# A change to a kernel

A Trainium2 kernel in raw Bass. Each change is traced through the code before it is run; then its result is given, and at the end why.

## The inputs

From the reference program:

~~~python
D_MODEL = 1024
BATCH = 1
SEQ = 512
DEPTH = 1
DEC_BATCH = 8
DEC_SEQ = 1
PAST_LEN = 2048
PAGE_SIZE = 128
D_RNN = 1280
RNN_BLOCKS = 16
RNN_BW = D_RNN // RNN_BLOCKS
CONV_W = 4
LRU_C = 8.0
N_HEADS = 16
N_KV = 4
HEAD_DIM = 64
GROUP = N_HEADS // N_KV
WINDOW = 128
ROPE_THETA = 10000.0
Q_W = N_HEADS * HEAD_DIM
KV_W = N_KV * HEAD_DIM
PEER_HEADS = 8
N_KEYS = 128
N_EXPERTS = N_KEYS * N_KEYS
PEER_DK = 256
PEER_DHALF = PEER_DK // 2
PEER_TOPK = 16
PEER_HK = PEER_HEADS * PEER_TOPK
PEER_CHUNK = 64
EPS = 1e-6
NEG = -1e30
IN_SPLITS = [D_RNN, 2 * D_RNN, 2 * D_RNN + Q_W, 2 * D_RNN + Q_W + KV_W,
             2 * D_RNN + Q_W + 2 * KV_W, 2 * D_RNN + Q_W + 2 * KV_W + D_MODEL]
D_IN = 2 * D_RNN + Q_W + 2 * KV_W + 2 * D_MODEL
kernel_name = "hybrid_rglru_swa_peer_decode_step"
~~~

The reference program's inputs, by name, type and shape:

~~~text
x_prompt: float32 [1, 512, 1024]
x_sample: float32 [8, 1, 1024]
state_conv: float32 [1, 8, 3, 1280]
state_rnn: float32 [1, 8, 1280]
cache_win_k: float32 [1, 8, 128, 4, 64]
cache_win_v: float32 [1, 8, 128, 4, 64]
c_prompt: float32 [1, 1024]
c_sample: float32 [8, 1024]
g_norm1: float32 [1, 1024]
g_norm2: float32 [1, 1024]
g_final: float32 [1024]
w_mod: float32 [1, 1024, 6144]
b_mod: float32 [1, 6144]
w_in: float32 [1, 1024, 6144]
conv_w: float32 [1, 4, 1280]
conv_b: float32 [1, 1280]
w_a: float32 [1, 16, 80, 80]
b_a: float32 [1, 1280]
w_i: float32 [1, 16, 80, 80]
b_i: float32 [1, 1280]
lam: float32 [1, 1280]
w_rnn_out: float32 [1, 1280, 1024]
sinks: float32 [1, 16]
w_attn_out: float32 [1, 1024, 1024]
w_out: float32 [1, 1024, 1024]
w_pq: float32 [1, 1024, 2048]
sub_keys: float32 [1, 8, 2, 128, 128]
u_tab: float32 [1, 16384, 1024]
v_tab: float32 [1, 16384, 1024]
~~~

## The kernel

This version passes the check below. Parts that the changes do not touch are left out, as marked.

~~~python
from contextlib import ExitStack
import concourse.bass as bass
from concourse import mybir
F32 = mybir.dt.float32
F32R = mybir.dt.float32r
U32 = mybir.dt.uint32
BF16 = mybir.dt.bfloat16
ALU = mybir.AluOpType
ACT = mybir.ActivationFunctionType
AX = mybir.AxisListType
P = 128
D = 1024
# ... lines 13 to 25 left out
TILES = SEQ // P
# ... lines 27 to 29 left out
PH, NKEYS, TOPK = 8, 128, 16
# ... lines 31 to 33 left out
SLOT = 8
# ... lines 35 to 41 left out
for _name, _w in (("ident", P), ("ones", P), ("mask", 2 * P), ("cos", N), ("sin", N), ("iota", TOPK),
                  ("gsel", NKV), ("turn", P), ("sel16", P), ("selT", P), ("zeros", P)):
# ... lines 44 to 54 left out
CP = CT * P
W = CP + NB
TOK = (CP, W)
# ... lines 58 to 61 left out
for _name, _w in (("ident", P), ("ones", P), ("mask", 2 * P), ("iota", TOPK), ("gsel", NKV), ("turn", P), ("sel16", P),
# ... lines 63 to 72 left out
COST = []
# ... lines 74 to 78 left out
MODS = {"first": [("mod", 0), ("mod", 1)], "second": [("mod", 2), ("mod", 3)] + [("modT", i) for i in range(4)],
        ("xr", 2): [("mod", 4)], ("xr", 4): [("modT", 4)], ("xr", 6): [("mod", 5)], ("xr", 8): [("modT", 5)],
        ("v", CT - 1): [("mod", 6)], ("band", RC - 1): [("modT", 6), ("mod", 7)], ("turn", QK_THEN[-2]): [("modT", 7)],
        "scores": [("mod", 8)], ("o", 0): [("modT", 8), ("mod", 9)], ("o", 1): [("modT", 9)],
        "norm": [("mod", 10), ("mod", 11)], "rows": [("modT", 10), ("modT", 11)]}
def _plan():
    def product(ch, name, i=0, pieces=(), cost=0.0):
        NO[ch, name, i] = len(NO)
        COST.append(cost)
# ... lines 88 to 102 left out
    def chunk(ch):
# ... lines 104 to 112 left out
        for c in QK_FIRST:
            block(ch, "qk", c)
            if last is not None:
                product(ch, "turn", last, (), 0.45)
            last = c
        band(ch, 1)
        for c in QK_THEN:
            block(ch, "qk", c)
            product(ch, "turn", last, (), 0.45)
            mods(ch, ("turn", last))
            last = c
        product(ch, "turn", last, (), 0.45)
# ... lines 125 to 181 left out
SPLIT_NO = {p: n for n, p in enumerate(q for q in PIECES if q[0] == 0 and q[1] in ("gate_r", "gate_a", "attn", "out"))}
NSPLIT, NHI = len(SPLIT_NO), 3
# ... lines 184 to 186 left out
    slot, nth, after, last, count, place = {}, {}, {}, {}, {}, [0, 0]
# ... lines 188 to 200 left out
GROUPS = 2 * HEADS
PARTS = 4
SAMPLE_HEAD = HEADS - PH
SAMPLE_GROUP = 2 * SAMPLE_HEAD
ORDER = list(range(TILES - 1)) + [TILES, TILES - 1]
LAST_GROUP = [2 * PH * (t + 1) - 1 for t in range(TILES - 1)] + [SAMPLE_GROUP, GROUPS]
def _group(g):
    head, part = divmod(g, 2) if g <= SAMPLE_GROUP else (SAMPLE_HEAD + 1 + (g - SAMPLE_GROUP - 1) // 2, (g - SAMPLE_GROUP - 1) % 2)
    return head, part, next(o for o, last in enumerate(LAST_GROUP) if g <= last)
GROUP = [_group(g) for g in range(GROUPS + 1)]
FIRST_GROUP = [next(g for g, (head, _, _) in enumerate(GROUP) if head == h) for h in range(HEADS + 1)]
TURN_NO = [g if g < SAMPLE_GROUP else g - 1 for g in range(GROUPS + 1)]
RANK_FROM = [PARTS * g - 2 * PARTS + 2 * int(h in (1, 2)) for h, g in enumerate(FIRST_GROUP)]
STAGE_AT = [f + 1 if h in (1, 2, CT * PH) else f - 1 for h, f in enumerate(RANK_FROM)]
HALF_WAY = NO[1, "keys", 0] + 1
HALF_QUARTER = PARTS * (2 * PH * CT - 2)
LAST_QUARTER = HALF_QUARTER + 20
U_SLOTS = V_SLOTS = SLOT * (GROUPS + 1)
# ... lines 219 to 225 stand in the diff
    share = [4 + len(slots) for slots in V_AT]
    for (lo, hi), quarters in (((PEER_FROM, HALF_WAY), HALF_QUARTER), ((HALF_WAY, NPRODUCTS), LAST_QUARTER - HALF_QUARTER)):
        total, spent, at = sum(COST[lo:hi]), 0.0, lo
        begun = len(limits) // parts
        gathers = [share[begun + i // parts] for i in range(quarters * parts)]
        for i in range(quarters * parts):
            goal = total * sum(gathers[:i + 1]) / sum(gathers)
            while at < hi and spent + COST[at] / 2 <= goal:
                spent += COST[at]
                at += 1
            limits.append(at)
        limits[-1] = hi
    return limits
def _v_slots():
    quarters, done, k = [], 0, 0
    window = PARTS * 2 * PH * CT
    while done < V_SLOTS:
        early = V_FIRST * max(0, min(k, V_TURN) - V_LAG) + V_SECOND * max(0, min(k, window) - V_TURN)
        before = V_FIRST * (V_TURN - V_LAG) + V_SECOND * (window - V_TURN)
        late = (V_SLOTS - before) * max(0, k - window) / (U_QUARTERS + V_LAG + 1 - window)
        known = SLOT * ((k - V_LAG) // PARTS + 1) if k >= V_LAG else 0
        goal = min(int(early + late), known, V_SLOTS, done + 4)
        quarters.append(list(range(done, goal)))
        done = max(done, goal)
        k += 1
    return quarters
V_AT = _v_slots()
MIDDLE = _limits(2)[0::2]
LIMITS = _limits(2)[1::2]
# ... lines 255 to 261 stand in the diff
V_BEFORE = [max([e for e in range(g) if (e in IN_U_PLACE) == (g in IN_U_PLACE)], default=None) for g in range(GROUPS + 1)]
V_NTH = [sum(1 for e in range(g + 1) if (e in IN_U_PLACE) == (g in IN_U_PLACE)) for g in range(GROUPS + 1)]
BANK_FROM = -(-(LAST_QUARTER + 1 - DOTS_LAG) // PARTS)
BANK_OF = {CT: 1, CT + 1: 0, CT + 2: 1}
BANK_AT = {CT: LAST_QUARTER, CT + 1: LAST_QUARTER + 1, CT + 2: PARTS * (LAST_GROUP[CT] + 1) + DOTS_LAG + 1}
U_FILLS = [len(range(j, U_SLOTS, UPLACES)) for j in range(SLOT)]
U_LAST = [range(j, U_SLOTS, UPLACES)[-1] for j in range(SLOT)]
A_H = 0
A_XC = A_H + 2 * CW
# ... lines 271 to 279 left out
A_TURN = A_SPREAD + NTURN * SLOT * 32
# ... lines 281 to 283 left out
A_END = A_HOT + 2 * TOPK * TOPK
# ... lines 285 to 294 left out
def peer_program(nc, X, Wd, O):
    ctx = ExitStack()
    with ctx:
        def sb(name, shape, dt=F32):
            return ctx.enter_context(nc.sbuf_tensor(name, shape, dt))
        def sem(name):
            return ctx.enter_context(nc.semaphore(name))
        def rounded(name, at, n):
            with ExitStack() as place:
                if at:
                    place.enter_context(nc.sbuf_tensor(name + "_before", [P, at], F32))
                return place.enter_context(nc.sbuf_tensor(name, [P, n], F32R))[:, :].rearrange("p (k n) -> p k n", k=DC)
        h_hi, h_lo, o_hi, o_lo, m_hi, m_lo = [rounded(name, at, DC * CP) for name, at in (
            ("h_hi", A_HHI), ("h_lo", A_HLO), ("o_hi", A_OHI), ("o_lo", A_OLO), ("m_hi", A_MHI), ("m_lo", A_MLO))]
        w_hi = [rounded(f"w_hi{i}", at, D) for i, at in enumerate(A_HI)]
        w_lo = [rounded(f"w_lo{i}", at, D) for i, at in enumerate(
            [A_RING + s * SLOTW for s in range(OWN)] + [A_V + s * SLOTW for s in range(EXTRA)])]
        def packed(name, at, n):
            with ExitStack() as place:
                place.enter_context(nc.sbuf_tensor(name + "_before", [P, at], F32))
                return place.enter_context(nc.sbuf_tensor(name, [P, n], BF16))[:, :]
        onehot, keyx = packed("onehot", A_HOT, 2 * TOPK * TOPK), packed("keyx", A_HOT + TOPK * TOPK, 2 * TOPK * TOPK)
        arena = sb("arena", [P, A_END])
        const = sb("const", [P, NLOCAL])
        par = sb("par", [P, NPAR])
        mod = sb("mod", [P, 6 * DC, NCOND])
        small = sb("small", [P, DC * NCOND + NSTATE])
        v_row = sb("v_row", [P, 4, KVW])
        kprev = sb("kprev", [P, 2, P])
        stat = sb("stat", [P, 2, 5 * G])
# ... lines 325 to 331 stand in the diff
        acc += [ctx.enter_context(nc.psum_tensor(f"acc{i}", [P, 512], F32)) for i in range(1, NACC)]
        turned = ctx.enter_context(nc.psum_tensor("turned", [P, 512], F32))
        y = ctx.enter_context(nc.psum_tensor("y", [P, 2, 512], F32))
        x_rows = nc.dram_tensor("x_rows", (TILES + 1, P, D), F32, kind="Internal").ap()
        key_rows = nc.dram_tensor("key_rows", (TILES, P, 2 * D), F32, kind="Internal").ap()
        key_srows = nc.dram_tensor("key_srows", (NB, 2 * D), F32, kind="Internal").ap()
        def area(a, n, c=None):
            v = arena[:, a:a + n]
            return v if c is None else v.rearrange("p (c n) -> p c n", c=c)
# ... lines 341 to 343 left out
        def prm(name, c=None):
            a, w = PAR_COLS[name]
            return par[:, a:a + w] if c is None else par[:, a:a + w].rearrange("p (c n) -> p c n", c=c)
# ... lines 347 to 358 left out
        ring = [area(at, SLOTW) for at in [A_RING + s * SLOTW for s in range(OWN)] + [A_V + s * SLOTW for s in range(EXTRA)]]
# ... lines 360 to 395 left out
        spread = [area(A_SPREAD + i * SLOT * 32, SLOT * 32) for i in range(NTURN)]
        apart = [area(A_TURN + i * 2 * P, 2 * P) for i in range(2)]
        to_rows = area(A_TURN + 512, SLOT * 32)
        column, sixteenth, to_gather = area(A_TURN + 768, 32), area(A_TURN + 800, 16), area(A_TURN + 816, SLOT)
        stage = [area(A_STAGE + a * 2 * NKEYS, 2 * NKEYS) for a in range(2)]
        cand = area(A_CAND, TOPK * TOPK)
        best = pk[:, 64:96].rearrange("p (s k) -> p s k", s=2)
        fv, fexp = pk[:, 96:112], pk[:, 112:128]
        gs = [pk[:, 144 + 16 * a:160 + 16 * a] for a in range(3)]
        nfv, fsum, frec = pk[:, 288:289], pk[:, 289:290], pk[:, 290:291]
        dots = [pk[:, 8 * q:8 * q + 8] for q in range(2)]
        gl = pk[:, 16:24]
        fstat = pk[:, 24:28]
        w_s = pk[:, 32:40]
        known = pk[:, 296:296 + 2 * SLOT * NWEIGHTS].rearrange("p (g t k) -> p g t k", g=NWEIGHTS, t=2)
        wcol = [known[:, i, 1, :] for i in range(NWEIGHTS)]
# ... lines 412 to 418 stand in the diff
        s_ready = sem("s_ready")
        s_free = [sem(f"s_free{i}") for i in range(NACC)]
        s_d, s_a = sem("s_d"), sem("s_a")
        s_sig0, s_cond = sem("s_sig0"), sem("s_cond")
        s_h = sem("s_h")
        s_sq = sem("s_sq")
        s_hi, s_lo, s_hhi, s_hlo, s_ohi, s_olo = [sem(n) for n in ("s_hi", "s_lo", "s_hhi", "s_hlo", "s_ohi", "s_olo")]
        s_tap, s_cv, s_conv = sem("s_tap"), sem("s_cv"), sem("s_conv")
        s_elam, s_lam = sem("s_elam"), sem("s_lam")
        s_tanh, s_decay, s_var, s_root = sem("s_tanh"), sem("s_decay"), sem("s_var"), sem("s_root")
        s_gates, s_state = sem("s_gates"), sem("s_state")
        s_kz, s_rot, s_keyz = sem("s_kz"), sem("s_rot"), sem("s_keyz")
        s_hg = sem("s_hg")
        s_sm, s_exp, s_prob = sem("s_sm"), sem("s_exp"), sem("s_prob")
        s_sv, s_smax, s_sa, s_o = sem("s_sv"), sem("s_smax"), sem("s_sa"), sem("s_o")
        s_stale = sem("s_stale")
        s_mg, s_x1 = sem("s_mg"), sem("s_x1")
        s_sp = [sem(f"s_sp{i}") for i in range(NSPILL)]
        s_st = sem("s_st")
        s_stage = [sem(f"s_stage{i}") for i in range(2)]
        s_top, s_fv, s_fexp, s_idx, s_gs = sem("s_top"), sem("s_fv"), sem("s_fexp"), sem("s_idx"), sem("s_gs")
        s_keyi, s_keyx, s_nfv, s_names = sem("s_keyi"), sem("s_keyx"), sem("s_nfv"), sem("s_names")
        s_sw, s_stores = sem("s_sw"), sem("s_stores")
        s_sidx, s_idxread = sem("s_sidx"), sem("s_idxread")
        s_u = [sem(f"s_u{j}") for j in range(UPLACES)]
        s_vt = [sem(f"s_vt{j}") for j in range(SLOT)]
# ... lines 445 to 450 stand in the diff
        s_yfree, s_x2, s_rms, s_fin, s_store = sem("s_yfree"), sem("s_x2"), sem("s_rms"), sem("s_fin"), sem("s_store")
        s_passed = sem("s_passed")
        def await_product(eng, ch, name, i=0):
            n = NO[ch, name, i]
            eng.wait_ge(s_ready, n + 1)
            return acc[n % NACC]
        def release(ins, ch, name, i=0):
            ins.then_inc(s_free[NO[ch, name, i] % NACC], 1)
# ... lines 459 to 477 left out
            for pair in range(PH // 2):
                for t in range(CT + ch):
                    SPILL_NO[ch, "keys", (CT + ch) * pair + t] = len(SPILL_NO)
        A_SPILLS = sum(1 for key in SPILL_NO if key[0] == 0)
        class Course:
            def __init__(self, steps):
                self.steps = steps
                self.at = -1
            def until(self, limit):
                while self.at < limit:
                    self.at = next(self.steps, NPRODUCTS)
        def fresh(g):
            head, part, _ = GROUP[g]
            old = [e for e in range(g) if 2 * GROUP[e][0] + GROUP[e][1] == 2 * head + part - NWEIGHTS]
            return (2 * head + part) % NWEIGHTS, TURN_NO[old[0]] + 1 if old else 0
        block = ctx.enter_context(nc.Block())
        @block.sync
        def _(sp):
            order = list(PIECES)
            loaded = [0]
            stored = [0]
            def load(p):
# ... lines 500 to 503 left out
                if name in ("band", "rnn"):
                    src = Wd[name][i]
                elif name == "v":
                    src = Wd[name][0][:, i * D:(i + 1) * D]
                elif name == "keys":
                    src = Wd[name][i // 2][:, i % 2 * 512:i % 2 * 512 + 512]
                else:
                    src = Wd[name][i // 2][:, i % 2 * D:(i % 2 + 1) * D]
                sp.dma_start(ring[s][:, 0:PIECE_COLS.get(name, D)], src).then_inc(s_w[s], 16)
# ... lines 513 to 528 left out
            def dense():
                sp.dma_start(small[:, 0:DC * NCOND], X["cT"]).then_inc(s_c, 16)
                load_until((0, "mod", 3))
                sp.dma_start(xT[:, :, 0:CP], X["xT"].rearrange("p (c n) -> p c n", c=DC)[:, :, 0:CP]).then_inc(s_x, 16)
                sp.dma_start(par[:, :], X["par"]).then_inc(s_par, 16)
                a, b = CONST_COLS["ident"][0], LOCAL_COLS["ident"][0]
                sp.dma_start(const[:, b:b + 2 * P], X["const"][:, a:a + 2 * P]).then_inc(s_const, 16)
                load_until((0, "mod", 15))
                a, b = CONST_COLS["mask"][0], LOCAL_COLS["mask"][0]
                sp.dma_start(const[:, b:b + 2 * P], X["const"][:, a:a + 2 * P]).then_inc(s_const2, 16)
                a, b, w = CONST_COLS["iota"][0], LOCAL_COLS["iota"][0], TOPK + NKV + 3 * P
                sp.dma_start(const[:, b:b + w], X["const"][:, a:a + w]).then_inc(s_const2, 16)
                sp.dma_start(states[:, RC * 3:RC * 27], X["conv_state"]).then_inc(s_conv0, 16)
                for name in ("cos", "sin"):
                    a, b = CONST_COLS[name][0], LOCAL_COLS[name][0]
                    sp.dma_start(const[:, b:b + CP], X["const"][:, a:a + CP]).then_inc(s_cs, 16)
                for ch in range(2):
                    yield from load_while(NO[ch, "s", 0])
                    if ch == 0:
                        sp.dma_start(O["win_k"], X["keep_k"]).then_inc(s_st, 16)
                        sp.dma_start(O["win_v"], X["keep_v"]).then_inc(s_st, 16)
                    else:
# ... lines 551 to 562 left out
                        sp.dma_start(area(A_CACHE, 2048), X["caches"][:, 0:2048]).then_inc(s_kc, 16)
# ... lines 564 to 566 left out
                        sp.dma_start(area(A_CACHE, 2048), X["caches"][:, 2048:4096]).then_inc(s_vc, 16)
# ... lines 568 to 570 left out
                    n, at = TOK[ch], ch * CP
                    sp.dma_start(x1[:, :, 0:n], X["xT"].rearrange("p (c n) -> p c n", c=DC)[:, :, at:at + n]).then_inc(s_xres, 16)
                    yield from load_while(NO[ch, "out", DC - 1] + 1)
                    if ch == 0:
                        yield NO[ch, "out", DC - 1]
                        await_product(sp, ch, "out", DC - 1)
                        sp.dma_start(xT, X["xT"].rearrange("p (c n) -> p c n", c=DC)[:, :, CP:N]).then_inc(s_x, 16)
                        sp.wait_ge(s_rot, RC)
                        for name in ("cos", "sin"):
                            a, b = CONST_COLS[name][0], LOCAL_COLS[name][0]
                            sp.dma_start(const[:, b:b + W], X["const"][:, a + CP:a + N]).then_inc(s_cs, 16)
# ... lines 582 to 624 left out
            def store_tile(tile):
                sp.wait_ge(s_fin, ORDER.index(tile) + 1)
# ... lines 627 to 632 left out
            for k in range(QUARTERS + 8):
                if k == 4:
                    sp.dma_start(gfin, X["gfin"]).then_inc(s_gfin, 16)
                if k < len(LIMITS):
                    course.until(LIMITS[k])
                if k in STAGE_AT[1:]:
                    load_stage(STAGE_AT.index(k, 1))
                if k == RANK_FROM[SAMPLE_HEAD] + 5:
                    sp.wait_ge(s_idx, SAMPLE_HEAD + 1)
                    for e in range(2):
                        sp.dma_start(eidx_s[e:P:2, :], eidx[SAMPLE_HEAD % NINDEX][0:PH * NB, SLOT * e:SLOT * e + SLOT]).then_inc(s_sidx, 16)
# ... lines 644 to 660 left out
        def _(pe):
# ... lines 662 to 710 left out
            def sum_early(k):
                pe.wait_ge(s_sq, DC + k + 1)
                return pe.matmul(turned[:, 0:CP], ones, squares2[:, k, 0:CP], start=(k == 0), stop=(k == DC - 1), skip_group_check=True)
# ... lines 714 to 727 left out
            def turned_rows(ch, c):
                a, n = take(ch, "turn", c), TOK[ch]
# ... lines 730 to 732 left out
                pe.matmul(a[:, 0:n], cst("turn"), qk[:, c, 0:n], start=True, stop=True).then_inc(s_ready, 1)
# ... lines 734 to 804 left out
            def token_rows(ch, name, src):
                for i in range(2 * (CT + ch)):
# ... lines 807 to 810 left out
                    for k in range(4):
                        mm = pe.transpose(a[0:rows, k * P:(k + 1) * P], src[:, 4 * h + k, t * P:t * P + rows], ident)
# ... lines 813 to 834 left out
            def chunk(ch):
# ... lines 836 to 847 left out
                for c in QK_FIRST:
                    yield NO[ch, "qk", c]
                    project(ch, "qk", c, hT)
                    if last is not None:
# ... lines 852 to 854 left out
                for c in QK_THEN:
# ... lines 856 to 858 left out
                    yield from modulations(ch, ("turn", last))
                    last = c
                yield NO[ch, "turn", last]
# ... lines 862 to 959 left out
                for h in range(2):
# ... lines 961 to 964 left out
                    for k in range(4):
# ... lines 966 to 968 left out
                        else:
                            mm = pe.matmul(a[:, k * P:(k + 1) * P], gain[:, 0:1].to_broadcast([P, P]), ident, start=True, stop=True)
                    mm.then_inc(s_ready, 1)
            def dense():
                pe.wait_ge(s_cond, 2)
                yield from modulations(0, "first")
                yield NO[0, "norm", 0]
                first_norm(0)
# ... lines 977 to 992 stand in the diff
                pe.wait_ge(s_spread, g + 1)
                if first and o:
                    pe.wait_ge(s_yfree, o)
                rows_v, landed = (u_row, s_u) if g in IN_U_PLACE else (vt_row, s_vt)
                for j in range(QUAD * a, QUAD * a + QUAD):
                    pe.wait_ge(landed[j], 16 * (V_NTH[g] + (U_FILLS[j] if g in IN_U_PLACE else 0)))
                for h in range(2):
                    for q in range(QUAD):
                        j = QUAD * a + q
                        rows = slice(32 * q, 32 * q + 32) if g != SAMPLE_GROUP else slice(0, 32)
                        mm = pe.matmul(y[rows, h, :], spread[g % NTURN][:, 32 * j:32 * j + 32], rows_v[j][:, h * 512:(h + 1) * 512],
                                       start=first and (g != SAMPLE_GROUP or q == 0), stop=True, skip_group_check=True)
                mm.then_inc(s_vrd, 1)
            course = Course(dense())
            course.until(PEER_FROM)
            for k in range(QUARTERS):
                if k < len(LIMITS):
                    course.until(MIDDLE[k])
                if SUMS_LAG <= k < len(V_AT) + SUMS_LAG:
                    for s in V_AT[k - SUMS_LAG]:
                        if s % QUAD == QUAD - 1:
# ... lines 1014 to 1019 stand in the diff
        def _(act):
            mine = [0]
            def link(ins):
                mine[0] += 1
                ins.then_inc(s_a, 1)
                act.wait_ge(s_a, mine[0])
            eps = prm("eps")
            def take(ch, name, i=0):
                return await_product(act, ch, name, i)
            def modulations(ch, place):
                for what, i in MODS.get(place, ()) if ch == 0 else ():
                    if what == "mod":
                        yield NO[0, "mod", i]
                        a = take(0, "mod", i)
                        release(act.copy(mrow[i], a[:, 0:P]), 0, "mod", i)
# ... lines 1035 to 1039 left out
            def round_piece(n):
                p = next(q for q in SPLIT_NO if SPLIT_NO[q] == n)
                src = await_piece(act, p)
                if n >= NHI:
                    before = next(q for q in SPLIT_NO if SPLIT_NO[q] == n - NHI)
                    await_product(act, *before)
                act.copy(w_hi[n % NHI], src[:, 0:D].rearrange("p (k n) -> p k n", k=DC)).then_inc(s_hi, 1)
            def root(ch, which):
                n = TOK[ch]
                a = take(ch, "norm", which)
                if ch == 0 and which:
                    a = turned
# ... lines 1052 to 1073 left out
            def query(ch, c):
                a, n = take(ch, "qk", c), TOK[ch]
                release(act.copy(qk[:, c, 0:n], a[:, 0:n]), ch, "qk", c)
# ... lines 1077 to 1083 left out
            def att_copies(ch, i):
                if i >= 2:
                    await_product(act, ch, "o", i - 2)
                for kb in range(0 if ch or i >= NKV else 1, 2):
                    yield NO[ch, "t", 2 * i + kb]
                    a = take(ch, "t", 2 * i + kb)
                    release(act.copy(probsT[i % 2][:, kb, :], a[:, :]), ch, "t", 2 * i + kb)
# ... lines 1091 to 1103 left out
            def sample_stage(n):
# ... lines 1105 to 1112 left out
                elif n == 2:
                    release(act.copy(sp_pT, a[:, 0:P]), 1, "sample", 2)
            def spill_rows(ch, name, i, rows=P):
# ... lines 1116 to 1119 left out
                release(act.copy(spill[k % NSPILL][0:rows, :], a[0:rows, :]), ch, name, i)
            def chunk(ch):
                n = TOK[ch]
                cw, cb = prm("convw", CONV), prm("convb")
                for c in range(RC):
# ... lines 1125 to 1130 left out
                    link(act.copy(xwin[c % 3][:, 0:3], st_conv[:, c, :]))
                    release(act.copy(xwin[c % 3][:, 3:3 + n], a[:, 0:n]), ch, "xr", c)
# ... lines 1133 to 1136 left out
                for t in range(CT + ch):
                    yield NO[ch, "v", t]
                    a, rows = take(ch, "v", t), rows_of(t)
                    release(act.copy(v_row[0:rows, v_slot(ch, t), :], a[0:rows, 0:KVW]), ch, "v", t)
# ... lines 1141 to 1144 left out
                else:
                    act.wait_ge(s_h, DC)
                    for k in range(DC):
                        act.copy(h_hi[:, k, :], hT[:, k, 0:CP]).then_inc(s_hhi, 1)
# ... lines 1149 to 1159 left out
                for i, c in enumerate(QK_THEN):
# ... lines 1161 to 1164 left out
                    yield from modulations(ch, ("turn", last))
# ... lines 1166 to 1185 left out
                for c in range(DC):
                    yield NO[ch, "gate_r", c]
                    merge_gate(ch, "gate_r", c)
                    if ch == 0:
                        round_piece(c + NHI)
                        if c == 2:
                            act.wait_ge(s_o, 1)
                            for k in range(DC):
                                act.copy(o_hi[:, k, :], qk[:, k, 0:CP]).then_inc(s_ohi, 1)
# ... lines 1195 to 1226 left out
                for pair in range(PH // 2):
                    for c in range(4 * pair, 4 * pair + 4):
                        yield NO[ch, "pq", c]
                        a = take(ch, "pq", c)
                        release(act.copy(pq[c // PH][:, c % PH, 0:n], a[:, 0:n]), ch, "pq", c)
                        if ch == 0 and c == 1:
                            yield NO[0, "first", 0]
                            a = take(0, "first", 0)
                            release(act.copy(stage[0], a[:, 0:2 * NKEYS]), 0, "first", 0)
# ... lines 1236 to 1239 left out
                    for i in range(0 if pair else 2 * (CT + ch)):
# ... lines 1241 to 1244 left out
                        release(act.copy(dst, a[0:rows_of(t), :]), ch, "rowsh", i)
                    if pair == 1:
                        if ch:
                            for h in range(2):
                                yield NO[ch, "spread", h]
                                a = take(ch, "spread", h)
                                release(act.copy(h_samples[:, h * 512:(h + 1) * 512], a[:, :]), ch, "spread", h)
# ... lines 1252 to 1269 left out
            def spread_keys(head):
                act.wait_ge(s_keyi, head + 1)
                if head:
                    act.wait_ge(s_names, head)
                to = keyx.rearrange("p (s i n) -> p s i n", s=2, i=TOPK)
                act.activation(to[:, 0], keyi[:, 0:16].unsqueeze(2).to_broadcast([P, TOPK, TOPK]), ACT.Copy, scale=float(NKEYS))
                act.copy(to[:, 1], keyi[:, 16:32].unsqueeze(2).to_broadcast([P, TOPK, TOPK])).then_inc(s_keyx, 1)
# ... lines 1277 to 1283 left out
            def number(head):
                act.wait_ge(s_names, head + 1)
                if head - NINDEX == SAMPLE_HEAD:
                    act.wait_ge(s_sidx, 16 * 2)
                elif head >= NINDEX:
                    act.wait_ge(s_idxread, head - NINDEX + int(head - NINDEX < SAMPLE_HEAD))
                at = fresh(FIRST_GROUP[head])[0]
                act.copy(eidx[head % NINDEX].rearrange("p (g k) -> p g k", g=2), known[:, at:at + 2, 0, :]).then_inc(s_idx, 1)
            def weights(g):
                head, part, _ = GROUP[g]
                if g != SAMPLE_GROUP:
# ... lines 1295 to 1302 left out
                at, over = fresh(g)
                if over:
                    act.wait_ge(s_apart, over)
                act.activation(gl, dots[g % 2], ACT.Gelu).then_inc(s_gl, 1)
                act.wait_ge(s_gl, g + 1)
                for j in range(SLOT):
                    ins = act.activation(wcol[at][:, j:j + 1], gl[:, j:j + 1], ACT.Copy, scale=gains[:, j:j + 1])
                ins.then_inc(s_wcol, 1)
            def turn(g):
                n = TURN_NO[g]
                if g >= NTURN:
                    act.wait_ge(s_vrd, 2 * (g - NTURN + 1))
                if g == SAMPLE_GROUP:
                    act.wait_ge(s_wcol, g + 1)
                    for j in range(SLOT):
                        ins = act.activation(spread[g % NTURN][:, 32 * j:32 * j + 32], cst("selT")[:, 0:32], ACT.Copy,
# ... lines 1319 to 1329 stand in the diff
                else:
                    for b in range(1 + 2 * BANK_OF[o], 3 + 2 * BANK_OF[o]):
                        act.wait_ge(s_free[b], len(range(b, NPRODUCTS, NACC)))
                act.copy(h_banks[BANK_OF[o]][:, :, :], h_of[o].rearrange("p (h n) -> p h n", h=2)).then_inc(s_bank, 1)
            def take_sums(o):
                tile = ORDER[o]
                if o == TILES:
                    act.activation(fstat[:, 3:4], eps, ACT.Sqrt)
# ... lines 1338 to 1343 left out
                act.copy(dst[0:rows, :].rearrange("p (h n) -> p h n", h=2), y[0:rows, :, :]).then_inc(s_yfree, 1)
            def root_mean_square(o):
                tile = ORDER[o]
                rows = P if tile < TILES else NB
                src, junk = (ysum, xin) if tile < TILES else (hcur[1], xin_s)
                act.wait_ge(s_x2, o + 1)
                act.activation(junk[0:rows, :], src[0:rows, :], ACT.Square, accum_out=fstat[0:rows, 0:1]).then_inc(s_rms, 1)
# ... lines 1351 to 1355 left out
            exponentials(0)
            number(0)
            for k in range(QUARTERS):
                for o in BANK_AT:
                    if k == BANK_AT[o]:
                        bank_rows(o)
                if k in TILE_AT:
                    take_sums(TILE_AT.index(k))
# ... lines 1364 to 1369 stand in the diff
                    spread_keys(RANK_FROM.index(k - 3, 1))
                if k - 5 in RANK_FROM[1:]:
                    number(RANK_FROM.index(k - 5, 1))
                    exponentials(RANK_FROM.index(k - 5, 1))
                if k - 2 in TILE_AT:
                    root_mean_square(TILE_AT.index(k - 2))
                if k < len(LIMITS):
                    course.until(LIMITS[k])
# ... lines 1378 to 1380 left out
        def _(dve):
# ... lines 1382 to 1405 left out
            def modulations(ch, place):
                for what, i in MODS.get(place, ()) if ch == 0 else ():
                    if what == "modT":
                        yield NO[0, "modT", i]
                        a = await_product(dve, 0, "modT", i)
                        release(dve.tensor_tensor(mod[:, 4 * i:4 * i + 4, :], a[:, 0:P].rearrange("p (c n) -> p c n", c=4)[:, :, 0:NCOND],
                                                  bmod[:, 4 * i:4 * i + 4].unsqueeze(2).to_broadcast([P, 4, NCOND]), ALU.add), 0, "modT", i)
            def scale_rows(ch, which, dst, src, r):
# ... lines 1414 to 1416 left out
                for c in range(DC):
                    ins = dve.tensor_tensor(dst[:, c, 0:n], src[:, c, 0:n], r[:, 0:n], ALU.mult)
                link(ins)
            def gains(shift, g):
                gain = mod[:, shift + DC:shift + 2 * DC, :]
                link(dve.scalar_tensor_tensor(gain, gain, 1.0, g.unsqueeze(2).to_broadcast([P, DC, NCOND]), ALU.add, ALU.mult))
            def modulate(ch, shift, rows, to):
                gain = mod[:, shift + DC:shift + 2 * DC, :]
                if ch:
                    link(dve.tensor_tensor(rows[:, :, CP:W], rows[:, :, CP:W], gain[:, :, 1:NCOND], ALU.mult))
                    link(dve.tensor_tensor(rows[:, :, CP:W], rows[:, :, CP:W], mod[:, shift:shift + DC, 1:NCOND], ALU.add))
                    if to is not rows:
                        dve.tensor_copy(to[:, :, CP:W], rows[:, :, CP:W])
                for c in range(DC):
                    dve.tensor_scalar(to[:, c, 0:CP], rows[:, c, 0:CP], gain[:, c, 0:1], mod[:, shift + c, 0:1],
# ... lines 1432 to 1443 left out
            def sample_conv():
                cw, cb = prm("convw", CONV), prm("convb")
                out = xc[:, :, CP:W]
                def tap(k):
                    return cw[:, k, :].unsqueeze(2).to_broadcast([P, RC, NB])
                dve.wait_ge(s_conv0, 16)
                link(dve.tensor_tensor(out, newx, tap(CONV - 1), ALU.mult))
                link(dve.tensor_tensor(out, out, cb.unsqueeze(2).to_broadcast([P, RC, NB]), ALU.add))
# ... lines 1452 to 1481 left out
            def rotate(ch, c):
                n = TOK[ch]
                a = await_product(dve, ch, "turn", c)
                dve.tensor_tensor(a[:, 0:n], a[:, 0:n], cst("sin")[:, 0:n], ALU.mult)
                link(dve.tensor_tensor(qk[:, c, 0:n], qk[:, c, 0:n], cst("cos")[:, 0:n], ALU.mult))
                release(dve.tensor_tensor(qk[:, c, 0:n], qk[:, c, 0:n], a[:, 0:n], ALU.add), ch, "turn", c)
                await_read(dve, ch, "turn", c)
# ... lines 1489 to 1520 left out
            def att_normalise(ch, i):
# ... lines 1522 to 1525 left out
                dve.tensor_tensor(probs[i % 2], probs[i % 2], st[:, 3 * G:4 * G].unsqueeze(2).to_broadcast([P, G, 2 * P]),
# ... lines 1527 to 1538 left out
            def sample_queries():
# ... lines 1540 to 1546 left out
                for kk in range(2):
                    ins = dve.tensor_tensor(sp_prod.rearrange("p (b k h) -> p b k h", b=NB, k=2)[:, :, kk, :],
                                            sp_q.rearrange("p (b k h) -> p b k h", b=NB, k=2)[:, :, kk, :],
                                            qk[:, 2 * G + kk, CP:W].unsqueeze(2).to_broadcast([P, NB, 2 * G]), ALU.mult)
                ins.then_inc(s_sv, 1)
            def sample_stage(n):
                a = await_product(dve, 1, "sample", n)
                if n == 1:
                    await_read(dve, 1, "sample", 0)
                    link(dve.tensor_copy(sp_s[:, 0:P], a[:, 0:P]))
                    release(dve.tensor_tensor(sp_vm.rearrange("p (g d) -> p g d", g=NKV), a[:, 256:512].rearrange("p (g d) -> p g d", g=NKV),
                                              cst("gsel").unsqueeze(2).to_broadcast([P, NKV, HD]), ALU.mult), 1, "sample", 1)
                    await_read(dve, 1, "sample", 1)
                    dve.tensor_reduce(sp_v, sp_vm.rearrange("p (g d) -> p d g", g=NKV), AX.X, ALU.add)
                    link(dve.tensor_reduce(sp_st[:, 0:1], sp_s, AX.X, ALU.max))
# ... lines 1562 to 1613 left out
            def chunk(ch):
# ... lines 1615 to 1635 left out
                for c in QK_FIRST[:-1]:
                    yield NO[ch, "turn", c]
# ... lines 1638 to 1642 left out
                yield NO[ch, "turn", QK_FIRST[-1]]
# ... lines 1644 to 1646 left out
                yield NO[ch, "turn", QK_THEN[0]]
                rotate(ch, QK_THEN[0])
                scans(ch, 1, (7, 8))
                yield NO[ch, "turn", QK_THEN[1]]
# ... lines 1651 to 1656 left out
                for c in QK_THEN[2:-1]:
                    yield NO[ch, "turn", c]
                    rotate(ch, c)
                    yield from modulations(ch, ("turn", c))
                yield NO[ch, "turn", QK_THEN[-1]]
# ... lines 1662 to 1748 left out
            def dot_products(g, js):
                o = GROUP[g][2]
                if js[0] == 0:
                    if g >= 2:
                        dve.wait_ge(s_wcol, g - 1)
                    if g == 0 or GROUP[g - 1][2] != o:
# ... lines 1755 to 1760 left out
                for j in js:
                    nth, place = divmod(SLOT * g + j, UPLACES)
                    row, h = u_row[place], h_of[o]
                    if g >= BANK_FROM:
                        dve.wait_ge(s_bank, o - CT + 1)
                        row, h = row.rearrange("p (h n) -> p h n", h=2), h_banks[BANK_OF[o]][:, :, :]
                    dve.wait_ge(s_u[place], 16 * (nth + 1))
                    dve.tensor_tensor_reduce(row, row, h, 1.0, 0.0, ALU.mult, ALU.add,
# ... lines 1769 to 1792 left out
            def best_sums():
                rank(dve.tensor_tensor(cand.rearrange("p (i j) -> p i j", i=TOPK), best[:, 0, :].unsqueeze(2).to_broadcast([P, TOPK, TOPK]),
                                       best[:, 1, :].unsqueeze(1).to_broadcast([P, TOPK, TOPK]), ALU.add))
# ... lines 1796 to 1804 left out
            def experts(head):
                dve.wait_ge(s_fv, head + 1)
                dve.tensor_scalar(pos2[:, 0:16], posi, 4, None, ALU.logical_shift_right)
                rank(dve.tensor_scalar(pos2[:, 16:32], posi, TOPK - 1, None, ALU.bitwise_and))
                rank(dve.tensor_copy(places.rearrange("p s n -> p (s n)"), pos2))
                rank(dve.tensor_tensor(onehot.rearrange("p (s i n) -> p s i n", s=2, i=TOPK), counts.unsqueeze(1).to_broadcast([P, 2, TOPK, TOPK]),
                                       places.unsqueeze(2).to_broadcast([P, 2, TOPK, TOPK]), ALU.is_equal))
                dve.wait_ge(s_keyx, head + 1)
                rank(dve.tensor_tensor(onehot, onehot, keyx, ALU.mult))
                at, over = fresh(FIRST_GROUP[head])
                if over:
                    dve.wait_ge(s_apart, over + 1)
                if head:
                    dve.wait_ge(s_idx, head)
                dve.tensor_reduce(known[:, at:at + 2, 0, :], onehot.rearrange("p (m g k) -> p g k m", g=2, k=SLOT), AX.X, ALU.add).then_inc(s_names, 1)
            def sieves():
                dve.wait_ge(s_const, 16)
                dve.wait_ge(s_const2, 32)
                link(dve.tensor_copy(counts, cst("iota").unsqueeze(2).to_broadcast([P, TOPK, TOPK])))
                link(dve.tensor_reduce(sixteenth, ident.rearrange("p (a s) -> p s a", s=16), AX.X, ALU.add))
                link(dve.tensor_reduce(to_gather.rearrange("p (a q) -> p a q", a=2), ident.rearrange("p (q a s) -> p a q s", q=QUAD, a=2), AX.X, ALU.add))
# ... lines 1826 to 1839 stand in the diff
                if head - 3 == SAMPLE_HEAD:
                    dve.wait_ge(s_sw, 16 * 2)
                elif head >= 3:
                    dve.wait_ge(s_wcol, FIRST_GROUP[head - 2])
                dve.tensor_scalar(gs[head % 3], fexp, frec, None, ALU.mult).then_inc(s_gs, 1)
                dve.wait_ge(s_gs, head + 1)
            def add_residual(o):
                tile = ORDER[o]
# ... lines 1848 to 1877 left out
            for k in range(QUARTERS):
                if DOTS_LAG <= k < U_QUARTERS + DOTS_LAG:
                    g, q = divmod(k - DOTS_LAG, PARTS)
                    dot_products(g, (2 * q,))
                    if k < len(LIMITS):
                        course.until(MIDDLE[k])
                    dot_products(g, (2 * q + 1,))
                if k - 2 in RANK_FROM[1:]:
                    best_keys(RANK_FROM.index(k - 2, 1))
                if k - 3 in RANK_FROM[1:]:
                    best_sums()
                if k - 4 in RANK_FROM[1:]:
# ... lines 1890 to 1895 stand in the diff
                    add_residual(TILE_AT.index(k - 1))
                if k - 3 in TILE_AT:
                    final_norm(TILE_AT.index(k - 3))
                if k < len(LIMITS):
                    course.until(LIMITS[k])
            if TILE_AT[TILES] + 1 >= QUARTERS:
                add_residual(TILES)
            if TILE_AT[TILES] + 3 >= QUARTERS:
                final_norm(TILES)
        @block.gpsimd
        def _(pool):
            def settled():
                pool.sem_inc(s_passed, 1)
            def gather(row, table, idx, signal, more):
                settled()
                pool.indirect_dma_start(out=row, out_offset=None, in_=table,
                                        in_offset=bass.IndirectOffsetOnAxis(ap=idx, axis=0), **more).then_inc(signal, 16)
            def gather_u(g, j):
                head, part, _ = GROUP[g]
                if j == 0:
                    if g == SAMPLE_GROUP:
# ... lines 1917 to 1922 left out
                idx = eidx[head % NINDEX][:, part * SLOT + j:part * SLOT + j + 1] if g != SAMPLE_GROUP else eidx_s[:, j:j + 1]
                gather(u_row[n % UPLACES], X["u_tab"], idx, s_u[n % UPLACES], {"engine_sem": s_idxread} if part and j == SLOT - 1 else {})
            def gather_v(g, j):
                row, signal = (u_row[j], s_u[j]) if g in IN_U_PLACE else (vt_row[j], s_vt[j])
                if g == 0:
                    pool.wait_ge(s_ready, EXTRA_OVER)
                elif V_BEFORE[g] is None:
                    pool.wait_ge(s_urd, U_LAST[j] + 1)
                else:
                    pool.wait_ge(s_vrd, 2 * V_BEFORE[g] + j // QUAD + 1)
                if g == SAMPLE_GROUP:
                    gather(row, X["v_tab"], eidx_s[:, j:j + 1], signal, {})
# ... lines 1935 to 1941 stand in the diff
            def dense():
                yield NO[0, "qk", 9]
                clear_keys(0)
                for k in range(DC):
                    pool.wait_ge(s_hhi, k + 1)
                    pool.tensor_tensor(h_lo[:, k, :], hT[:, k, 0:CP], h_hi[:, k, :].bitcast(F32), ALU.subtract).then_inc(s_hlo, 1)
                for k in range(DC):
                    pool.wait_ge(s_ohi, k + 1)
# ... lines 1950 to 1964 left out
def kernel(**inputs):
# ... lines 1966 to 1990 left out
    weights = {
# ... lines 1992 to 2027 left out
    fix("iota", np.arange(TOPK)[None, :])
    turn = np.zeros((P, P))
    turn[p ^ HH, p] = np.where(p % HD < HH, -1.0, 1.0)
    fix("turn", turn)
# ... lines 2032 to 2039 left out
    arrays = {
# ... lines 2041 to 2046 left out
        "gfin": np.tile(z["g_final"], (P, 1)), "u_tab": one["u_tab"], "v_tab": one["v_tab"],
# ... lines 2048 to 2051 left out
    sent, X, Wd, O = {}, {}, {}, {}
    for group, made in ((arrays, X), (weights, Wd)):
        for name, a in group.items():
            a = np.ascontiguousarray(a)
            tag = ("in_" if made is X else "w_") + name
            sent[tag] = a
            made[name] = nc.dram_tensor(tag, a.shape, mybir.dt.from_np(a.dtype), kind="ExternalInput").ap()
    for name, shape in outs.items():
        O[name] = nc.dram_tensor(f"out_{name}", shape, F32, kind="ExternalOutput").ap()
    peer_program(nc, X, Wd, O)
# ... lines 2062 to 2075 left out
~~~

## The check

Each version is built for the chip and then run in the instruction-level simulator with its race detector on. The run must end, and the outputs must be finite and agree with the reference within bounds. A version can fail by a data race, a semaphore race, a deadlock, NaN or inf, wrong values, a read of memory that it has not written, or a refusal by the build. The simulator fills memory that was never written with NaN and refuses most reads of bytes that still belong to an earlier tile.

## Change 1, to the kernel above

~~~diff
--- before.py
+++ after.py
@@ -219,7 +219,7 @@
 U_QUARTERS = U_SLOTS // 2
 QUAD = 4
 V_FIRST, V_SECOND, V_LAG, V_TURN = 2.0, 1.0, 10, 68
-DOTS_LAG, TURN_LEAD, SUMS_LAG = 2, 3, 2
+DOTS_LAG, NAMES_LEAD, TURN_LEAD, SUMS_LAG = 2, 6, 2, 2
 WEIGHTS_LAG = PARTS + DOTS_LAG
 def _limits(parts):
     limits = []
@@ -255,7 +255,7 @@
 QUARTERS = len(V_AT) + SUMS_LAG + 1
 TILE_AT = [next(k for k, slots in enumerate(V_AT) if SLOT * last + SLOT - 1 in slots) + SUMS_LAG for last in LAST_GROUP]
 V_FROM = [next(k for k, slots in enumerate(V_AT) if SLOT * g in slots) for g in range(GROUPS + 1)]
-NWEIGHTS, NINDEX, NTURN = 26, 3, 3
+NWEIGHTS, NINDEX, NTURN, NNAMES = 26, 3, 3, 4
 assert all(g + NWEIGHTS > (V_FROM[g] + 4) // PARTS + 2 for g in range(GROUPS))
 assert all(V_FROM[g] - TURN_LEAD > PARTS * g + WEIGHTS_LAG for g in range(GROUPS))
 IN_U_PLACE = [g for g in range(SAMPLE_GROUP + 1, GROUPS + 1) if V_FROM[g] > U_QUARTERS and (GROUPS - g) % 2 == 0]
@@ -325,7 +325,7 @@
         counts = sb("counts", [P, TOPK * TOPK], BF16)[:, :].rearrange("p (i n) -> p i n", i=TOPK)
         places = sb("places", [P, 2 * TOPK], BF16)[:, :].rearrange("p (s n) -> p s n", s=2)
         pk = sb("pk", [P, 296 + 2 * SLOT * NWEIGHTS])
-        pku = sb("pku", [P, 88 + TOPK * NINDEX + SLOT * NTURN], U32)
+        pku = sb("pku", [P, 88 + TOPK * NINDEX + SLOT * NNAMES], U32)
         acc = [ctx.enter_context(nc.psum_tensor("acc0", [P, 512], F32))]
         with ExitStack() as place:
             h_banks = [place.enter_context(nc.psum_tensor(f"h_bank{i}", [P, 2, 512], F32)) for i in range(2)]
@@ -412,7 +412,7 @@
         keyi, posi, pos2 = pku[:, 0:32], pku[:, 32:48], pku[:, 48:80]
         eidx_s = pku[:, 80:88]
         eidx = [pku[:, 88 + TOPK * a:88 + TOPK * (a + 1)] for a in range(NINDEX)]
-        vidx = [pku[:, 88 + TOPK * NINDEX + SLOT * a:88 + TOPK * NINDEX + SLOT * (a + 1)] for a in range(NTURN)]
+        vidx = [pku[:, 88 + TOPK * NINDEX + SLOT * a:88 + TOPK * NINDEX + SLOT * (a + 1)] for a in range(NNAMES)]
         s_c, s_par, s_x, s_const, s_const2, s_conv0 = [sem(n) for n in ("s_c", "s_par", "s_x", "s_const", "s_const2", "s_conv0")]
         s_cs, s_xres, s_kc, s_vc = sem("s_cs"), sem("s_xres"), sem("s_kc"), sem("s_vc")
         s_w = [sem(f"s_w{i}") for i in range(OWN + EXTRA)]
@@ -445,6 +445,7 @@
         s_urd, s_vrd = sem("s_urd"), sem("s_vrd")
         s_bank = sem("s_bank")
         s_gl, s_wcol = sem("s_gl"), sem("s_wcol")
+        s_split, s_named = sem("s_split"), sem("s_named")
         s_mask, s_apart, s_turned, s_vidx, s_spread, s_vidxread = [sem(n) for n in ("s_mask", "s_apart", "s_turned", "s_vidx", "s_spread", "s_vidxread")]
         s_gfin = sem("s_gfin")
         s_xin, s_xins = sem("s_xin"), sem("s_xins")
@@ -977,16 +978,21 @@
                 yield from modulations(0, "second")
                 for ch in range(2):
                     yield from chunk(ch)
-            def turn(g):
+            def turn_names(g):
                 n = TURN_NO[g]
-                pe.wait_ge(s_apart, n + 1)
+                pe.wait_ge(s_split, n + 1)
                 if n == 0:
                     pe.wait_ge(s_mask, 1)
                     await_read(pe, 0, "norm", 1)
                 else:
+                    pe.wait_ge(s_vidx, n)
+                pe.matmul(turned[:, 256:256 + SLOT], apart[n % 2][:, 0:P], to_gather, start=True, stop=True).then_inc(s_named, 1)
+            def turn(g):
+                n = TURN_NO[g]
+                pe.wait_ge(s_apart, n + 1)
+                if n:
                     pe.wait_ge(s_spread, SAMPLE_GROUP if g == SAMPLE_GROUP + 1 else g)
-                pe.matmul(turned[:, 0:SLOT * 32], apart[n % 2][:, P:2 * P], to_rows, start=True, stop=True)
-                pe.matmul(turned[:, 256:256 + SLOT], apart[n % 2][:, 0:P], to_gather, start=True, stop=True).then_inc(s_turned, 1)
+                pe.matmul(turned[:, 0:SLOT * 32], apart[n % 2][:, P:2 * P], to_rows, start=True, stop=True).then_inc(s_turned, 1)
             def expert_sums(g, a):
                 o = GROUP[g][2]
                 first = a == 0 and (g == 0 or GROUP[g - 1][2] != o)
@@ -1014,6 +1020,8 @@
                             expert_sums(s // SLOT, s % SLOT // QUAD)
                 if k < len(LIMITS):
                     course.until(LIMITS[k])
+                if k + NAMES_LEAD - 1 in V_FROM and k + NAMES_LEAD - 1 != V_FROM[SAMPLE_GROUP]:
+                    turn_names(V_FROM.index(k + NAMES_LEAD - 1))
                 if k + TURN_LEAD - 1 in V_FROM and k + TURN_LEAD - 1 != V_FROM[SAMPLE_GROUP]:
                     turn(V_FROM.index(k + TURN_LEAD - 1))
         @block.scalar
@@ -1319,11 +1327,14 @@
                                              scale=wcol[fresh(g)[0]][:, j:j + 1])
                     ins.then_inc(s_spread, 1)
                     return
-                if n >= NTURN:
-                    act.wait_ge(s_vidxread, n - NTURN + 1)
                 act.wait_ge(s_turned, n + 1)
-                act.copy(vidx[n % NTURN], turned[:, 256:256 + SLOT]).then_inc(s_vidx, 1)
                 act.copy(spread[g % NTURN], turned[:, 0:SLOT * 32]).then_inc(s_spread, 1)
+            def turn_names(g):
+                n = TURN_NO[g]
+                if n >= NNAMES:
+                    act.wait_ge(s_vidxread, n - NNAMES + 1)
+                act.wait_ge(s_named, n + 1)
+                act.copy(vidx[n % NNAMES], turned[:, 256:256 + SLOT]).then_inc(s_vidx, 1)
             def bank_rows(o):
                 if o == CT + 2:
                     act.wait_ge(s_urd, SLOT * (LAST_GROUP[CT] + 1))
@@ -1364,6 +1375,8 @@
                 g, late = divmod(k - WEIGHTS_LAG, PARTS)
                 if late == 0 and 0 <= g <= GROUPS:
                     weights(g)
+                if k + NAMES_LEAD - 2 in V_FROM and k + NAMES_LEAD - 2 != V_FROM[SAMPLE_GROUP]:
+                    turn_names(V_FROM.index(k + NAMES_LEAD - 2))
                 if k + TURN_LEAD - 2 in V_FROM:
                     turn(V_FROM.index(k + TURN_LEAD - 2))
                 if k - 3 in RANK_FROM[1:]:
@@ -1826,14 +1839,21 @@
                 link(dve.tensor_reduce(column, ident.rearrange("p (q c) -> p c q", q=QUAD), AX.X, ALU.add))
                 dve.tensor_tensor(to_rows.rearrange("p (j c) -> p j c", j=SLOT), to_gather.unsqueeze(2).to_broadcast([P, SLOT, 32]),
                                   column.unsqueeze(1).to_broadcast([P, SLOT, 32]), ALU.mult).then_inc(s_mask, 1)
+            def spread_out(to, src):
+                return dve.tensor_tensor(to.rearrange("p (s k) -> p s k", s=16), src.unsqueeze(1).to_broadcast([P, 16, SLOT]),
+                                         sixteenth.unsqueeze(2).to_broadcast([P, 16, SLOT]), ALU.mult)
             def turn(g):
                 n = TURN_NO[g]
                 dve.wait_ge(s_wcol, g + 1)
                 if n >= 2:
                     dve.wait_ge(s_turned, n - 1)
-                dve.tensor_tensor(apart[n % 2].rearrange("p (t s k) -> p t s k", t=2, s=16),
-                                  known[:, fresh(g)[0], :, :].unsqueeze(2).to_broadcast([P, 2, 16, SLOT]),
-                                  sixteenth.unsqueeze(1).unsqueeze(3).to_broadcast([P, 2, 16, SLOT]), ALU.mult).then_inc(s_apart, 1)
+                spread_out(apart[n % 2][:, P:2 * P], known[:, fresh(g)[0], 1, :]).then_inc(s_apart, 1)
+            def turn_names(g):
+                n = TURN_NO[g]
+                dve.wait_ge(s_names, GROUP[g][0] + 1)
+                if n >= 2:
+                    dve.wait_ge(s_named, n - 1)
+                spread_out(apart[n % 2][:, 0:P], known[:, fresh(g)[0], 0, :]).then_inc(s_split, 1)
             def shares(head):
                 dve.wait_ge(s_fexp, head + 1)
                 rank(dve.reciprocal(frec, fsum))
@@ -1890,6 +1910,8 @@
                     experts(RANK_FROM.index(k - 4, 1))
                 if k - 6 in RANK_FROM[1:]:
                     shares(RANK_FROM.index(k - 6, 1))
+                if k + NAMES_LEAD in V_FROM and k + NAMES_LEAD != V_FROM[SAMPLE_GROUP]:
+                    turn_names(V_FROM.index(k + NAMES_LEAD))
                 if k + TURN_LEAD in V_FROM and k + TURN_LEAD != V_FROM[SAMPLE_GROUP]:
                     turn(V_FROM.index(k + TURN_LEAD))
                 if k - 1 in TILE_AT:
@@ -1935,7 +1957,7 @@
                     return
                 n = TURN_NO[g]
                 pool.wait_ge(s_vidx, n + 1)
-                gather(row, X["v_tab"], vidx[n % NTURN][:, j:j + 1], signal, {"engine_sem": s_vidxread} if j == SLOT - 1 else {})
+                gather(row, X["v_tab"], vidx[n % NNAMES][:, j:j + 1], signal, {"engine_sem": s_vidxread} if j == SLOT - 1 else {})
             def clear_keys(ch):
                 pool.wait_ge(s_conv, ch + 1)
                 pool.memset(area(A_P, NKV * 3 * P), 0.0).then_inc(s_kz, 1)
~~~

### Trace

1. The hunks, in order.
- Constants: `NAMES_LEAD` = 6 is new, `TURN_LEAD` goes from 3 to 2.
- `NNAMES` = 4 is new.
- `pku` grows by `SLOT` words.
- `vidx` has 4 slots, not 3.
- New semaphores `s_split`, `s_named`.
- PE: `turn` is split. `turn_names` writes `turned[:, 256:264]`, waits on `s_split`, `s_vidx`, increments `s_named`. `turn` writes `turned[:, 0:256]`, loses the `s_mask` and `norm` waits.
- PE loop: `turn_names` at `k + 5 == V_FROM[g]`, `turn` at `k + 1`.
- ACT: the `vidx` copy moves into `turn_names`, with waits on `s_vidxread`, `s_named`.
- ACT loop: `turn_names` at `k + 4`, `turn` at `k + 0`.
- DVE: `spread_out` writes the halves of `apart` separately; `turn_names` waits on `s_names`, `s_named`, increments `s_split`.
- DVE loop: `turn_names` at `k + 6`, `turn` at `k + 2`.
- Pool: the gather reads `vidx[n % NNAMES]`.

2. Schedule. `early = 2 * (k - 10)` up to k = 68. `known = 8 * ((k - 10) // 4 + 1)` does not bind. At k = 11 the goal is 2, so slots 0 and 1 are issued and `V_FROM[0]` = 11. At k = 15 the goal is 10 with slots 8 and 9, so `V_FROM[1]` = 15. In this stretch `V_FROM[g]` = F(g) = 4g + 11. The assert reads 4g + 9 > 4g + 6 and holds; later groups fall further behind, which only widens it. The first DVE `turn_names` is at k = 5, so no group is skipped for a negative k.

3. Program order per engine, with F = F(g):
- DVE: names(g) at F−6, turn(g) at F−2.
- PE: names(g) at F−5, turn(g) at F−1.
- ACT: names(g) at F−4, turn(g) at F.

Since F(g+1) = F+4, names(g+1) falls in the same quarter as turn(g) on each engine, and is issued first. PE: names(0) at k = 6, names(1) then turn(0) at k = 10, names(2) then turn(1) at k = 14. ACT: names(0) at 7, names(1) then turn(0) at 11, names(2) then turn(1) at 15.

4. The bank. `turned` is `psum_tensor("turned", [P, 512], F32)`: 2 KiB per partition, one bank. Columns 0:256 and 256:264 share it, and both matmul outputs and both copies cover 128 partitions, so all four quadrants. The Trainium skill, "PSUM — Partial Sum Buffer", states that two engines on one bank and quadrant at once collide even at disjoint columns, and that guards must go by bank, not by address. Before the change, `pe.wait_ge(s_spread, g)` followed both ACT copies of the previous group, so PE and ACT alternated on the bank.

5. Is PE turn(0) at k = 10 kept apart from ACT's copy of names(1)? PE issues `pe.matmul(turned[:, 256:256 + SLOT], ...).then_inc(s_named, 1)`, taking `s_named` to 2. ACT at k = 11 passes `act.wait_ge(s_named, 2)` and runs `act.copy(vidx[1], turned[:, 256:256 + SLOT])`. PE's next instruction is turn(0): `pe.wait_ge(s_apart, 1)`, no `s_spread` wait because n = 0, then the matmul into `turned[:, 0:256]`. `s_apart` comes from DVE turn(0) at k = 9, after `s_wcol >= 1`, which ACT raised at k = 6, before its names(1) copy. No wait on `s_vidx >= 2` precedes this matmul, and ACT's `s_named >= 2` does not imply `s_turned >= 1`. The PE write and the ACT read of the bank are unordered in both directions.

6. A middle trip, k = 14 on PE. names(2) waits `s_vidx >= 2`: ACT's names(1) copy is complete. ACT's next instruction at k = 11 is turn(0): `act.copy(spread[0], turned[:, 0:SLOT * 32])`. The names(2) matmul has no `s_spread` wait of its own. Does `s_split >= 3` imply it? DVE names(2) at k = 13 waits `s_names` and `s_named >= 1`; DVE's latest printed wait on ACT, `s_wcol >= g - 1` in `dot_products`, reaches only 1 by k = 10, and `turn(0)` also needs only 1. `expert_sums` first waits `s_spread >= 1` for slot 3, in `V_AT[12]`, at PE k = 14, ahead of names(2). That closes this pair for this trip. Then turn(1) waits `s_spread >= 1` and `s_apart >= 2`, neither covering ACT's names(2) copy at k = 15. The pair of step 5 repeats in every trip with spacing 4. Lines of the dense course are left out; they run before both matmuls in the quarter and cannot stand between them.

7. Written-bits. Each matmul has `start=True, stop=True` and overwrites its own columns; clearing the bank's bits leaves the other columns' data. Values are unaffected.

8. `apart`. DVE names(n) rewrites `apart[n % 2][:, 0:P]` after `s_named >= n - 1`, the completion of matmul n−2. DVE turn(n) rewrites `[:, P:2P]` after `s_turned >= n - 1`. Both halves are guarded, and PE reads them after `s_split` and `s_apart`.

9. `known[:, at, 0, :]`. The read waits `s_names >= head + 1`. For g = 0, `experts(0)` cannot come from the loop (`RANK_FROM[1:]`); its call is in lines left out. For head 1, `RANK_FROM[1]` = 8 − 8 + 2 = 2, `experts(1)` is at k = 6, and names(2) is at k = 13, so DVE does not wait on its own later work. Overwrite: `experts` waits `s_apart >= over + 1`, raised by DVE turn, which is issued after names of the same group on that engine.

10. Removed waits. turn(0) loses `s_mask` and `await_read(pe, 0, "norm", 1)`; names(0) executes both at PE k = 6, earlier in the same stream, so `to_rows` and the `sum_early` data are still covered. That wait moves from k = 9 to k = 6; whether the norm read is released by then depends on `PEER_FROM` and `LIMITS`, partly left out.

11. `vidx`. ACT names(4) at k = 23 writes slot 0 after `s_vidxread >= 1`, from the last gather of group 0 (slot 7, `V_AT[14]`). That gather needs only `s_vidx >= 1` and `s_ready`. In general names(n) needs the gathers of n−4, which need `s_vrd` of group n−5, from PE quarters before names(n). No cycle shows. PE names(n) waits `s_vidx >= n`, raised at ACT quarter F(n−1)−4, earlier than PE's F(n)−5.

12. Sample group. `TURN_NO` skips it and all three new loop tests exclude it, so `s_split`, `s_named`, `s_vidx` each count n+1 after group n. Shapes agree: 16 × 8 = 128 columns per half, u32 `vidx` slice of 8. `pku` grows by 32 bytes per partition; the SBUF total cannot be formed.

13. Weighing. Counts, shapes and SBUF reuse close, and no deadlock shows in the printed lines. The unordered pair of step 5 is structural: the `turn` matmul writes bank `turned` while `act.copy(vidx[...], turned[:, 256:256 + SLOT])` may read it, with both released by the names(1) matmul. It is first met at PE k = 10 and ACT k = 11. The forecast is a PSUM bank conflict reported as a data race.

Verdict before the run: it fails with a data race (chance of passing: 22 in 100).

### Result

The version failed with a data race.

~~~text
PsumBankConflict: PSUM bank conflict (core 0): Activation READ(turned) and the earlier PE WRITE(turned) both use PSUM bank 5, partitions 0-31, and nothing orders them: the earlier instruction is PE instruction #1787 and engine Activation is only synchronized with PE instructions through #1786.
Prior Instruction I-3012 :  PE Matmult wait:S[s_apart]>=1 out=[dt.float32@turned_set:[[512, 128], [1, 256]]] in=[dt.float32@arena_set+46896:[[48240, 128], [1, 256]], dt.float32@arena_set+46512:[[48240, 128], [1, 128]]] start_tensor_calc=True stop_tensor_calc=True tile_size=(128, 128) tile_position=(0, 0)  update:S[s_turned]++1
Current Instruction I-7359 : ACT TensorCopy wait:S[s_named]>=2 out=[dt.uint32@pku_set+144:[[168, 128], [1, 8]]] in=[dt.float32@turned_set+256:[[512, 128], [1, 8]]]  update:S[s_vidx]++1
~~~

## Trying a fix

Step 5 found this fault. The message's PE Matmult, waiting on `s_apart` >= 1, is `turn(0)` writing `turned[:, 0:256]`; the Activation copy waiting on `s_named` >= 2 is names(1), synchronized only through PE #1786, not #1787. Each matmul needs a wait for the preceding copy of either kind, `turn_names` included.

~~~diff
--- before.py
+++ after.py
@@ -987,4 +987,7 @@
                 else:
                     pe.wait_ge(s_vidx, n)
+                rows_before = [e for e in range(g) if e != SAMPLE_GROUP and V_FROM[e] + NAMES_LEAD - TURN_LEAD < V_FROM[g]]
+                if rows_before:
+                    pe.wait_ge(s_spread, rows_before[-1] + 1)
                 pe.matmul(turned[:, 256:256 + SLOT], apart[n % 2][:, 0:P], to_gather, start=True, stop=True).then_inc(s_named, 1)
             def turn(g):
@@ -993,4 +996,5 @@
                 if n:
                     pe.wait_ge(s_spread, SAMPLE_GROUP if g == SAMPLE_GROUP + 1 else g)
+                pe.wait_ge(s_vidx, sum(1 for e in range(GROUPS + 1) if e != SAMPLE_GROUP and V_FROM[e] <= V_FROM[g] + NAMES_LEAD - TURN_LEAD))
                 pe.matmul(turned[:, 0:SLOT * 32], apart[n % 2][:, P:2 * P], to_rows, start=True, stop=True).then_inc(s_turned, 1)
             def expert_sums(g, a):
~~~

The counts follow the program order, names first within a quarter, so PE and ACT alternate on `turned` at every group spacing. PE `turn` at quarter k now waits for an ACT copy as late as k + 1. That would deadlock if `take_sums` stood before the copy in that quarter; the likely spacings avoid this. Left-out lines and a fault hidden behind the first remain the risks, but passing is more likely than not. Chance of passing: 77 in 100.

The patched version passed the check.

The pass confirms that the added `s_vidx` wait in `turn` orders the reported pair, and that no deadlock follows in the simulator; the patched version was not run on a chip. It cures the fault and keeps the split. The `s_spread` wait in `turn_names` was not tested alone. The spacings called likely, and what `take_sums` waits for, rest on left-out lines.

## Why change 1 failed

The deciding rule is in the Trainium skill, "PSUM — Partial Sum Buffer": two engines on one bank and quadrant must be ordered, even at disjoint columns. In the original kernel `s_turned` rode on the second of the two matmuls, and both copies followed `act.wait_ge(s_turned, n + 1)`.

On a chip (not run), an overlap would by that page raise `PSUM_COLLISION`, status 1004, and could corrupt the gather indices read.

The trace in hindsight. Step 5 decided it, on the bank rule of step 4; both hold.

Step 6's other suspicion, a names matmul against the `spread` copy, was closed for one trip only; the patched version guards it with an `s_spread` wait in `turn_names`.

Step 2 overstates the widening. The `late` term brings the goal to `V_SLOTS` at k = `U_QUARTERS + V_LAG + 1`, so the gap narrows again towards the end; the assert still holds, since both versions were built.

Resting on left-out lines: step 9 (`experts(0)`), step 10 (the norm read at k = 6), step 11 (the Pool loop, behind "needs only") and step 12 (SBUF total). The patched version keeps these arrangements; its pass shows that they build and run in the simulator, not on the chip.

To carry over. When one matmul-then-copy exchange through a PSUM bank is split into two streams with separate semaphores, list in program order which matmuls and copies of both streams follow one another. Check that each copy is ordered against both streams' matmuls and that each matmul is ordered after both streams' earlier copies, by its own wait or through a chain of waits, since disjoint columns of one bank and quadrant still collide.
